# A change to a kernel

A Trainium2 kernel in Tile. Each change is traced through the code before it is run; then its result is given, and at the end why.

## The inputs

From the reference program:

~~~python
D_MODEL = 1024
BATCH = 1
SEQ = 512
DEPTH = 1
GDN_HEADS = 8
GDN_HEAD_DIM = 128
GDN_WIDTH = GDN_HEADS * GDN_HEAD_DIM
GDN_CHUNK = 64
CONV_K = 5
DIL_GROUPS = ((128, 1), (512, 4), (2048, 16))
DIL_N_GROUPS = 3
DIL_HEADS_PER_GROUP = 4
DIL_HEADS = DIL_N_GROUPS * DIL_HEADS_PER_GROUP
DIL_HEAD_DIM = 128
DIL_WIDTH = DIL_HEADS * DIL_HEAD_DIM
DIL_OUT_WIDTH = DIL_HEADS_PER_GROUP * DIL_HEAD_DIM
DIL_BLOCK = 64
REL_BUCKETS = 32
REL_MAX_DIST = 1024
D_FF = 4 * D_MODEL
EPS = 1e-6
NEG = -1e30
C_QA = 0
C_KA = C_QA + GDN_WIDTH
C_VA = C_KA + GDN_WIDTH
C_ZA = C_VA + GDN_WIDTH
C_AF = C_ZA + GDN_WIDTH
C_AB = C_AF + GDN_HEADS
C_BF = C_AB + GDN_HEADS
C_BB = C_BF + GDN_HEADS
C_QB = C_BB + GDN_HEADS
C_KB = C_QB + DIL_WIDTH
C_VB = C_KB + DIL_WIDTH
C_GA = C_VB + DIL_WIDTH
C_GB = C_GA + D_MODEL
IN_COLS = C_GB + D_MODEL
GRID_W = 64
HEAD_DIM = 64
RWKV_HEADS = 8
RWKV_WIDTH = RWKV_HEADS * HEAD_DIM
DECAY_RANK = 64
ICLR_RANK = 64
GATE_RANK = 128
NA_HEADS = 8
N_GROUPS = 4
def setup_inputs(seed=0):
    out = dict(first_inputs(seed))
    for name, value in second_inputs(seed + 1).items():
        if name != "x":
            out[name + "_2"] = value
    return out
def setup_inputs(seed=0):
    import zlib
    import numpy as np
    out = dict(_drawn_inputs(seed))
    spreads = {}
    factors = {'norm1_g_2': 5.305,
     'w_up_f_2': 3.574,
     'w_up_b_2': 3.596,
     'k_a_2': 2.777,
     'lnx_g_2': 64.0,
     'lnx_b_2': 64.0,
     'q_gain_2': 25.886,
     'k_gain_2': 27.119,
     'rpb_2': 31.662,
     'b_gate_2': 25.955,
     'norm2_g_2': 11.932,
     'b_router_group_2': 64.0,
     'b_router_expert_2': 28.2,
     'k_k_2': 7.341}
    for name, (base, spread) in spreads.items():
        noise = np.random.default_rng([zlib.crc32(name.encode()), seed]).standard_normal(out[name].shape)
        drawn = base * np.exp(spread * noise) if base else spread * noise
        out[name] = __import__('jax').numpy.asarray(drawn.astype(out[name].dtype))
    for name, factor in factors.items():
        out[name] = (out[name] * factor).astype(out[name].dtype)
    return out
~~~

## The kernel

This version passes the check below. Parts that the changes do not touch are left out, as marked.

~~~python
import math
from contextlib import ExitStack
import numpy as np
import concourse.bass as bass
import concourse.tile as tile
from concourse import mybir
F32 = mybir.dt.float32
F32R = mybir.dt.float32r
BF = mybir.dt.bfloat16
I32 = mybir.dt.int32
AF = mybir.ActivationFunctionType
OP = mybir.AluOpType
AX = mybir.AxisListType
PSUM = bass.MemoryType.PSUM
P = 128
S = 512
D = 1024
NH = 8
NEG = -1e30
class Ctx:
    def __init__(self, tc, a, stack):
        self.tc, self.nc, self.a = tc, tc.nc, a
        nc = self.nc
        self.cp = stack.enter_context(tc.tile_pool(name="consts", bufs=1))
        self.wp = stack.enter_context(tc.tile_pool(name="weights", bufs=3))
        self.pp = stack.enter_context(tc.tile_pool(name="psum", bufs=1, space=PSUM))
        self.sm = stack.enter_context(tc.tile_pool(name="small", bufs=4))
# ... lines 28 to 34 left out
        nc.vector.tensor_copy(self.identr, self.ident)
# ... lines 36 to 41 left out
        with tc.tile_pool(name="s8", bufs=1) as p:
# ... lines 43 to 46 left out
    def ps(self, tag, shape=(P, 512)):
        bufs = {"pj": 2, "pa": 3, "pb": 3}[tag]
        return self.pp.tile(list(shape), F32, name=tag, tag=tag, bufs=bufs)
    def wload(self, src, pool=None, bufs=None, rawp=None, rbufs=None, eng=None):
        nc = self.nc
        raw = (rawp or self.wp).tile([P, 1024], F32, name="wraw", bufs=rbufs)
        nc.sync.dma_start(raw, src)
        pool = pool or self.wp
        hi = pool.tile([P, 1024], F32R, name="whi", bufs=bufs)
        lo = pool.tile([P, 1024], F32R, name="wlo", bufs=bufs)
        nc.scalar.copy(hi, raw)
# ... lines 58 to 66 left out
        mm(ps, lh, rh, start=start, stop=False)
        mm(ps, lh, rl, start=False, stop=False)
        mm(ps, ll, rh, start=False, stop=stop)
    def proj(self, ps, w, act, nk=8):
        hi, lo = w
        hh, hl = act
        for k in range(nk):
            s = slice(k * P, (k + 1) * P)
            self.mm3(ps, hi[:, s], lo[:, s], hh[:, k], hl[:, k], k == 0, k == nk - 1)
    def rsqrt_small(self, v, n, rows=P):
        nc, sm = self.nc, self.sm
        t = sm.tile([P, n], I32, name="rs_i")
        nc.vector.tensor_scalar(t[:rows], v.bitcast(I32), 1, None, op0=OP.logical_shift_right)
        y = sm.tile([P, n], I32, name="rs_y")
        nc.vector.tensor_scalar(y[:rows], t[:rows], -1.0, 1597463007.0, op0=OP.mult, op1=OP.add)
        y = y[:rows].bitcast(F32)
        for _ in range(3):
            u = sm.tile([P, n], F32, name="rs_u")
            nc.vector.tensor_mul(u[:rows], y, y)
            nc.vector.tensor_mul(u[:rows], u[:rows], v)
            nc.vector.tensor_scalar(u[:rows], u[:rows], -0.5, 1.5, op0=OP.mult, op1=OP.add)
            y2 = sm.tile([P, n], F32, name="rs_y2")
            nc.vector.tensor_mul(y2[:rows], y, u[:rows])
            y = y2[:rows]
        return y
    def rms_scalar(self, parts, n, eps, scale=1.0):
        nc, sm = self.nc, self.sm
        ss = sm.tile([P, 2], F32, name="ssq")
        for i, p in enumerate(parts):
            junk = self.jp.tile([P, 1024], BF, name="junk", bufs=1)
            nc.scalar.activation(junk[:, :p.shape[-1]], p, AF.Square, accum_out=ss[:, i:i + 1])
        v = sm.tile([P, 1], F32, name="msq")
        if len(parts) == 2:
            nc.vector.tensor_add(v, ss[:, 0:1], ss[:, 1:2])
            src = v
        else:
            src = ss[:, 0:1]
        v2 = sm.tile([P, 1], F32, name="msq2")
        nc.vector.tensor_scalar(v2, src, scale / n, eps, op0=OP.mult, op1=OP.add)
        return self.rsqrt_small(v2, 1)
    def to_T(self, xn, act, t, tag="pa"):
        nc = self.nc
        hh, hl = act
        for g in range(2):
            ps = self.ps(tag, (P, 4, P))
            for k in range(4):
                c = (4 * g + k) * P
                nc.tensor.transpose(ps[:, k], xn[:, c:c + P], self.ident)
            sl = (slice(None), slice(4 * g, 4 * g + 4), slice(t * P, t * P + P))
            nc.scalar.copy(hh[sl], ps)
            nc.vector.tensor_sub(hl[sl], ps, hh[sl].bitcast(F32))
    def bcast_row(self, pool, src, n=D):
# ... lines 119 to 121 left out
    def rows_parts(self, pool, rows, n=8):
# ... lines 123 to 125 left out
        nc.scalar.copy(rh, rows)
# ... lines 127 to 131 left out
    def token_mm(self, act, nk, srcs, rp, done, nres=4):
        hh, hl = act
        acc = [[self.ps(tag) for tag in tags] for tags in (("pa", "pa"), ("pa", "pb"), ("pb", "pb"), ("pj", "pj"))]
# ... lines 135 to 148 left out
CONST_PARTS = [("ident", 128), ("uf", 128), ("ub", 128), ("mask_f", 128), ("mask_b", 128),
               ("onehot8", 64), ("onehot2", 32), ("gram_f", 128), ("gram_b", 128)]
CONST_COLS = sum(w for _, w in CONST_PARTS)
def shape_constants():
# ... lines 153 to 163 left out
    gram = [np.concatenate([si < ti, si <= ti], axis=1).astype(f), np.concatenate([si > ti, si >= ti], axis=1).astype(f)]
    c = np.concatenate([np.eye(128, dtype=f), uf, ub, np.where(i >= j, f(0), neg), np.where(i <= j, f(0), neg),
                        oh.reshape(128, 64), oh2.reshape(128, 32)] + gram, axis=1)
# ... lines 167 to 174 left out
def norm_in(k, src, gain, act):
    nc = k.nc
    g = k.bcast_row(k.np_, gain)
    for t in range(4):
        x = k.np_.tile([P, D], F32, name="nx", bufs=4)
        nc.sync.dma_start(x, src[t * P:(t + 1) * P])
        r = k.rms_scalar([x], D, 1e-6)
        xn = k.np_.tile([P, D], F32, name="nxn", bufs=2)
        nc.vector.scalar_tensor_tensor(xn, x, r, g, op0=OP.mult, op1=OP.mult)
        k.to_T(xn, act, t)
def gdn_rows(k, act):
# ... lines 186 to 191 left out
    nc.scalar.copy(wh, wab)
    nc.vector.tensor_sub(wl, wab, wh.bitcast(F32))
    ps = k.ps("pj")
# ... lines 195 to 200 left out
    nc.scalar.activation(ea, col[:, 0:1], AF.Exp)
# ... lines 202 to 204 left out
    nc.scalar.activation(th, ps[:32], AF.Tanh, scale=0.5)
    z = tp.tile([32, S], F32, name="z32")
    nc.vector.tensor_scalar(z, ps[:32], col[:, 1:2], None, op0=OP.add)
    u = tp.tile([32, S], F32, name="u32")
    nc.vector.scalar_tensor_tensor(u, z, -1.0, z, op0=OP.mult, op1=OP.max)
    nc.scalar.activation(u, u, AF.Exp, scale=-1.0)
    w = tp.tile([32, S], F32, name="w32")
    nc.vector.tensor_scalar(w, u, 1.0, None, op0=OP.add)
    lw = tp.tile([32, S], F32, name="lw32")
    nc.scalar.activation(lw, w, AF.Ln)
    nc.vector.scalar_tensor_tensor(u, w, -1.0, u, op0=OP.add, op1=OP.subtract)
    nc.vector.tensor_sub(lw, lw, u)
    nc.vector.scalar_tensor_tensor(z, z, 0.0, lw, op0=OP.max, op1=OP.add)
    nc.vector.tensor_scalar(z, z, nea, None, op0=OP.mult)
    pt = k.ps("pa", (P, 2, 4, 32))
    for c in range(4):
        nc.tensor.transpose(pt[:, 0, c], z[:, c * P:(c + 1) * P], k.ident[:32, :32])
        nc.tensor.transpose(pt[:, 1, c], th[:, c * P:(c + 1) * P], k.ident[:32, :32])
    gt = tp.tile([P, 4, 32], F32, name="gtok")
    nc.vector.tensor_copy(gt, pt[:, 0])
    be = k.gk.tile([P, 4, 16], F32, name="beta")
    nc.vector.tensor_scalar(be, pt[:, 1, :, 16:32], 0.5, 0.5, op0=OP.mult, op1=OP.add)
    nbe = k.gk.tile([P, 4, 16], F32, name="nbeta")
    nc.vector.tensor_scalar_mul(nbe, be, -1.0)
    pc = k.ps("pa", (P, 2, 4, 8))
# ... lines 230 to 234 left out
    nc.scalar.activation(neg, pc, AF.Exp)
    nc.vector.tensor_scalar_mul(neg, neg, -1.0)
    rows = []
    for d in range(2):
        pr = k.ps("pb")
        for c in range(4):
            nc.tensor.matmul(pr[:8, c * P:(c + 1) * P], gt[:, c, 8 * d:8 * d + 8], k.ub if d else k.uf,
# ... lines 242 to 244 left out
        nc.scalar.copy(rh, pr[:8])
        nc.vector.tensor_sub(rl, pr[:8], rh.bitcast(F32))
        rows.append((rh, rl))
    return be, nbe, ngc, neg, rows
def gdn_conv(k, act, tile_i, dst):
    nc, a = k.nc, k.a
    w = k.wload(a["w_in"][tile_i])
    ps = k.ps("pj")
# ... lines 253 to 255 left out
    nc.scalar.activation(acc, ps, AF.Copy, scale=cw[:, 2:3])
    for j in (0, 1, 3, 4):
        s = j - 2
        lo, hi = max(0, -s), S - max(0, s)
        nc.vector.scalar_tensor_tensor(acc[:, lo:hi], ps[:, lo + s:hi + s], cw[:, j:j + 1], acc[:, lo:hi],
                                       op0=OP.mult, op1=OP.add)
    th = k.gp.tile([P, S], F32, name="cth", bufs=2)
    nc.scalar.activation(th, acc, AF.Tanh, scale=0.5)
    nc.vector.scalar_tensor_tensor(dst, th, 1.0, acc, op0=OP.add, op1=OP.mult)
def gdn_prep(k, act, R):
# ... lines 266 to 268 left out
    be, nbe, ngc, neg, rows = R["rows"]
    R.update(be=be, neg=neg)
# ... lines 271 to 275 left out
    eg = k.gk.tile([P, 64], F32, name="eglast")
    sq_q = k.mid.tile([8, S], F32, name="ssq_q")
    R.update(kT=kT, zt=zt, el=el, eg=eg, sq_q=sq_q)
    spill_kv, spill_aq = R["spill_kv"], R["spill_aq"]
    ssq = k.ps("pb")
    for hg in range(2):
        hs = range(4 * hg, 4 * hg + 4)
        ssk = k.ps("pb")
        for h in hs:
            gdn_conv(k, act, 8 + h, kT[:, h])
            sq = k.gp.tile([P, S], F32, name="sq", bufs=1)
            nc.scalar.activation(sq, kT[:, h], AF.Square)
            nc.tensor.matmul(ssk[:8], k.onehot8[:, h * 8:h * 8 + 8], sq, start=h == 4 * hg, stop=h == 4 * hg + 3)
        rk = k.gp.tile([8, S], F32, name="rk")
        nc.scalar.activation(rk, ssk[:8], AF.Ln, bias=eps4)
        nc.scalar.activation(rk, rk, AF.Exp, scale=-0.5)
        rks = k.rows_parts(k.gp, rk)
        for h in hs:
# ... lines 294 to 296 left out
        for h in hs:
# ... lines 298 to 300 left out
            nc.scalar.activation(sq, qT, AF.Square)
# ... lines 302 to 305 left out
            for i, src in enumerate((kT[:, h], vT)):
                pt = k.ps("pb", (P, 4, P))
                for c in range(4):
                    nc.tensor.transpose(pt[:, c], src[:, c * P:(c + 1) * P], k.ident)
                nc.scalar.copy(kv[:, :, i], pt)
            nc.sync.dma_start(spill_kv[h], kv.rearrange("p c s x -> p (c s x)"))
            gk_ = k.ps("pa", (P, 4, P))
            gq_ = k.ps("pa", (P, 4, P))
# ... lines 314 to 319 left out
            for d in range(2):
                u0 = d * 32 + h * 4
                pb = k.ps("pa", (P, 4, P))
# ... lines 323 to 325 left out
                nc.scalar.activation(egt, pb, AF.Exp)
                last = 0 if d else P - 1
                nc.vector.tensor_copy(eg[:, u0:u0 + 4], egt[:, :, last])
                aq = k.gp.tile([P, 4, 2, P], F32, name="aq", bufs=2)
                nc.gpsimd.tensor_mul(aq[:, :, 1], qT.rearrange("p (c x) -> p c x", c=4), egt)
                for c in range(4):
                    nc.tensor.matmul(pb[:, c], k.identr, k.maskr["b" if d else "f"], start=False, stop=True,
                                     skip_group_check=True)
                e = k.gp.tile([P, 4, P], F32, name="edec", bufs=2)
                for c in range(4):
                    nc.scalar.activation(e[:, c], pb[:, c], AF.Exp, bias=ngc[:, d, c, h:h + 1])
# ... lines 337 to 342 left out
    nc.vector.tensor_scalar(sq_q, ssq[:8], 5.12e-4, 2.048e-9, op0=OP.mult, op1=OP.add)
def block_inverse(k, scr, scr2, write, read):
# ... lines 345 to 367 left out
    fl = lambda t, d: t[:, 32 * d:32 * d + 32].rearrange("p u x -> p (u x)")
# ... lines 369 to 373 left out
def merge32(k, zd, zdT, blk, zT64=None):
# ... lines 375 to 377 left out
    for half in range(2):
        us = range(16 * half, 16 * half + 16)
        ua = slice(16 * half, 16 * half + 16)
        py = k.ps("pa", (P, 16, 32))
        for d, pr in cases:
# ... lines 383 to 388 left out
        po = k.ps("pa", (P, 16, 32))
        for d, pr in cases:
# ... lines 391 to 394 left out
        for d, pr in cases:
# ... lines 396 to 399 left out
        pt = k.ps("pa", (P, 16, 32))
# ... lines 401 to 407 left out
def gdn_inverse(k, R):
# ... lines 409 to 424 left out
    def blk(r, d, us, c):
        us = slice(32 * d + us.start, 32 * d + us.stop) if isinstance(us, slice) else 32 * d + us
# ... lines 427 to 429 left out
    for q in range(4):
        us = range(8 * q, 8 * q + 8)
        py = k.ps("pa", (P, 8, 64))
# ... lines 433 to 438 left out
        po = k.ps("pa", (P, 8, 64))
# ... lines 440 to 447 left out
def gdn_chain(k, R):
    nc, hp = k.nc, k.hp
    kT, zt, el, eg, be, neg = (R[n] for n in ("kT", "zt", "el", "eg", "be", "neg"))
# ... lines 451 to 453 left out
    for step in range(4):
        for hg in range(2):
            for d in range(2):
# ... lines 457 to 469 left out
                    p1 = k.ps("pa", (P, 4, P))
# ... lines 471 to 476 left out
                p2 = k.ps("pa", (P, 4, P))
                vn = hp.tile([P, 4, P], F32, name="vnew", bufs=2)
                v2 = hp.tile([P, 4, P], F32, name="vnew2", bufs=2)
# ... lines 480 to 514 left out
        ps = k.ps("pj")
        k.proj(ps, w, act)
        th = k.fp.tile([P, S], F32, name="gth", bufs=3)
        nc.scalar.activation(th, ps, AF.Tanh, scale=0.5)
# ... lines 519 to 536 left out
    nc.scalar.activation(v, v, AF.Exp, scale=-0.5)
# ... lines 538 to 552 left out
        ps = k.ps("pj")
# ... lines 554 to 579 left out
            l0 = k.ps("pa", (P, 4, P))
            nc.tensor.matmul(l0.rearrange("p a b -> p (a b)"), qs[0][:, r], ks[0].rearrange("p a b -> p (a b)"),
                             start=True, stop=True)
            l1 = k.ps("pa", (P, 2, P))
# ... lines 584 to 626 left out
class Post:
# ... lines 628 to 631 left out
    def __call__(self, t, halves):
        k, nc, pool = self.k, self.k.nc, self.pool
        x = pool.tile([P, D], F32, name="px", bufs=self.bufs)
        nc.sync.dma_start(x, self.src[t * P:t * P + P])
        y = pool.tile([P, D], F32, name="py", bufs=self.bufs)
        hs = [slice(512 * h, 512 * h + 512) for h in range(2)]
# ... lines 638 to 678 left out
    ps = k.ps("pj")
    k.proj(ps, w, act)
    mu = k.mu[:, j]
    nc.scalar.activation(dst, ps, AF.Copy, scale=k.mu0[:, j:j + 1])
    nc.vector.scalar_tensor_tensor(dst[:, 1:], ps[:, :S - 1], mu[:, 0:1], dst[:, 1:], op0=OP.mult, op1=OP.add)
    nc.vector.scalar_tensor_tensor(dst[:, :S - 1], ps[:, 1:], mu[:, 1:2], dst[:, :S - 1], op0=OP.mult, op1=OP.add)
def rwkv_prep(k, act, R):
# ... lines 686 to 717 left out
        sq = gp.tile([P, S], F32, name="rt", bufs=7)
        nc.scalar.activation(sq, kT[:, j], AF.Square, scale=col[:, 4, j:j + 1])
        nc.tensor.matmul(ssk[:8], k.onehot2[:, 8 * j:8 * j + 8], sq, start=j == 0, stop=j == 3)
    rk = gp.tile([8, S], F32, name="rk")
    nc.scalar.activation(rk, ssk[:8], AF.Ln, bias=eps)
    nc.scalar.activation(rk, rk, AF.Exp, scale=-0.5)
    rks = k.rows_parts(gp, rk)
    bon = k.ps("pb")
    for j in range(4):
# ... lines 727 to 733 left out
        for d in range(2):
            hs = slice(64 * d, 64 * d + 64)
            t = lambda: gp.tile([P, S], F32, name="rt", bufs=7)
            v8 = lambda x: x.rearrange("p (c s) -> p c s", c=8)
            pw, pa = k.ps("pa"), k.ps("pa")
# ... lines 739 to 749 left out
            en = t()
# ... lines 751 to 771 left out
            gm = (k.gram_b if d else k.gram_f)[:, None, :].to_broadcast([P, 4, P])
# ... lines 773 to 777 left out
                    pg = k.ps("pa", (P, 4, P))
# ... lines 779 to 792 left out
        rr = gp.tile([P, S], F32, name="rt", bufs=7)
# ... lines 794 to 806 left out
    nc.scalar.activation(gl, gl, AF.Tanh, scale=0.5)
    nc.vector.tensor_scalar(gl, gl, 0.5, 0.5, op0=OP.mult, op1=OP.add)
def rwkv_inverse(k, R):
# ... lines 810 to 820 left out
    for q in range(4):
        for d in range(2):
            (nc.scalar.copy if q % 2 else nc.vector.tensor_copy)(zr[B32(q), d, :, cols(q)],
                                                               zd[B32(q), 32 * d:32 * d + 32])
    merge32(k, zd, zdT, lambda r, d, us, c: zr[B32(r), d, us, cols(c)])
def rwkv_chain(k, R):
# ... lines 827 to 829 left out
    for step in range(8):
        for d in range(2):
# ... lines 832 to 843 left out
            pg = k.ps("pa", (P, 4, 64))
# ... lines 845 to 852 left out
            pu = k.ps("pa", (P, 4, 64))
# ... lines 854 to 857 left out
            for e in range(2):
                nc.scalar.copy(vu[e][H[1 - e]], pu[H[1 - e]])
# ... lines 860 to 864 left out
            py = k.ps("pb", (P, 4, 64))
            for j in range(4):
                for e in range(2):
                    q = H[e]
                    if not first:
                        nc.tensor.matmul(py[q, j], st[q, d, j], ar[q, j, 1], start=True, stop=False)
                    nc.tensor.matmul(py[q, j], vu[e][:, j], mu[:, 2 * j + e, 1], start=first, stop=True)
            if step < 7:
                e4 = ec[:, d, c][:, :, None].to_broadcast([P, 4, 64])
# ... lines 874 to 879 left out
            if step < 4:
                nc.scalar.copy(y, py)
            else:
                nc.vector.tensor_add(y, y, py)
def rwkv_tail(k, R, ya):
# ... lines 885 to 891 left out
    sm = k.ps("pb")
# ... lines 893 to 898 left out
    for j in range(4):
# ... lines 900 to 903 left out
        nc.scalar.activation(sq, yT[:, j], AF.Square)
        nc.tensor.matmul(sv[:8], k.onehot2[:, 8 * j:8 * j + 8], sq, start=j == 0, stop=j == 3)
    var = tp.tile([8, S], F32, name="gvar")
    nc.scalar.activation(var, sv[:8], AF.Ln, bias=eps, scale=1.0 / 64)
    nc.scalar.activation(var, var, AF.Exp, scale=-0.5)
    vrows = k.rows_parts(tp, var)
    for j in range(4):
# ... lines 911 to 918 left out
        nc.vector.scalar_tensor_tensor(t, t, lnx[:, 1, j:j + 1], u, op0=OP.add, op1=OP.add)
# ... lines 920 to 922 left out
        nc.scalar.copy(ya[0][:, j], t)
        nc.vector.tensor_sub(ya[1][:, j], t, ya[0][:, j].bitcast(F32))
def na(k, act, yb):
# ... lines 926 to 931 left out
    for j in range(4):
        qk = []
        for i in range(2):
# ... lines 935 to 938 left out
            nc.scalar.copy(x, ps)
            sq = qp.tile([P, S], F32, name="nasq", bufs=1)
            nc.scalar.activation(sq, ps, AF.Square)
            ss = k.ps("pb")
            nc.tensor.matmul(ss[:8], k.onehot2[:, 0:8], sq, start=True, stop=True)
            r = qp.tile([8, S], F32, name="nar", bufs=1)
            nc.scalar.activation(r, ss[:8], AF.Ln, bias=eps, scale=1.0 / 64)
            nc.scalar.activation(r, r, AF.Exp, scale=-0.5)
            pb = k.ps("pb")
            k.bcast(pb, 8, k.rows_parts(qp, r))
            if i == 0:
                t = qp.tile([P, S], F32, name="nasq", bufs=1)
                nc.vector.scalar_tensor_tensor(t, x, gain[:, 0:1], pb, op0=OP.mult, op1=OP.mult)
                nc.scalar.copy(x.rearrange("p (b r x) -> p r b x", b=4, r=8),
# ... lines 953 to 957 left out
        ps = k.ps("pj")
        k.proj(ps, w, act)
        vw = qp.tile([P, 4, 8, 32], F32, name="navw")
        pr = ps.rearrange("p (r c) -> p r c", c=64)
        for b, c0 in enumerate((0, 8, 24, 32)):
            nc.scalar.copy(vw[:, b], pr[:, :, c0:c0 + 32])
        vt = qp.tile([P, 4, 2, P], F32, name="navt", bufs=2)
        for b2 in range(2):
            pt = k.ps("pb", (P, 2, 2, P))
            for b in range(2):
                for h in range(2):
                    nc.tensor.transpose(pt[:, b, h], vw[:, 2 * b2 + b, 4 * h:4 * h + 4].rearrange("p r c -> p (r c)"),
                                        k.ident)
            nc.scalar.copy(vt[:, 2 * b2:2 * b2 + 2], pt)
        po = k.ps("pj", (P, 4, 8, 16))
        for e in range(2):
# ... lines 974 to 976 left out
            for b2 in range(2):
                pl = k.ps("pa", (P, 2, 256))
                for b in range(2):
                    c0 = (0, 8, 24, 32)[2 * b2 + b]
                    nc.tensor.matmul(pl[:, b], qk[0][q, (2 * b2 + b) * P:(2 * b2 + b) * P + P],
# ... lines 982 to 984 left out
                nc.vector.tensor_add(L, pl, tab[:, b2:b2 + 2])
                mx = k.sm.tile([P, 2], F32, name="namx")
                nc.vector.reduce_max(mx, L, axis=AX.X)
                nc.vector.tensor_scalar_mul(mx, mx, -1.0)
                su = k.sm.tile([P, 2], F32, name="nasu")
                for b in range(2):
                    nc.scalar.activation(L[:, b], L[:, b], AF.Exp, bias=mx[:, b:b + 1], accum_out=su[:, b:b + 1])
                nc.vector.reciprocal(su, su)
# ... lines 993 to 995 left out
                for x in range(4):
                    nc.tensor.transpose(pt[:, x], L[:, x // 2, P * (x % 2):P * (x % 2) + P], k.ident)
                pts = qp.tile([P, 4, P], F32, name="napt", bufs=2)
                nc.scalar.copy(pts, pt)
# ... lines 1000 to 1006 left out
        nc.scalar.copy(yh, pv)
        nc.vector.tensor_sub(yl, pv, yh.bitcast(F32))
def gates2(k, act, spill_g):
# ... lines 1010 to 1013 left out
    for j in range(16):
        w = k.wload(k.a["w_in_2"][27 + j])
        ps = k.ps("pj")
        k.proj(ps, w, act)
        th = k.fp.tile([P, S], F32, name="gth", bufs=3)
        nc.scalar.activation(th, ps, AF.Tanh, scale=0.5, bias=hb[:, j:j + 1])
        nc.sync.dma_start(spill_g[j], th)
def merge2(k, ya, yb, spill_g, m):
    nc = k.nc
    for j in range(8):
        hi, lo = k.wload(k.a["w_o_2"][j])
        g = []
        for x, y in ((0, ya), (1, yb)):
# ... lines 1027 to 1031 left out
            nc.vector.scalar_tensor_tensor(t, t, 1.0, ps, op0=OP.add, op1=OP.mult)
            g.append(t)
        nc.gpsimd.tensor_add(g[0], g[0], g[1])
        nc.scalar.copy(m[0][:, j], g[0])
        nc.vector.tensor_sub(m[1][:, j], g[0], m[0][:, j].bitcast(F32))
NE = 32
SLOT = 64
MORE = S - SLOT
class Route:
    def __init__(self, k, pool, x1, h_d, xs):
        self.__dict__.update(k=k, pool=pool, x1=x1, h_d=h_d, xs=xs)
# ... lines 1043 to 1045 left out
        nc.sync.dma_start(self.wr, a["w_router"])
        self.br = pool.tile([P, 36], F32, name="br")
        b = a["b_router"]
        nc.sync.dma_start(self.br, bass.AP(tensor=b.tensor, offset=b.offset, ap=[[0, P], [1, 36]]))
        kp = k.mk
        self.cm = kp.tile([P, MOE_COLS], F32, name="cmoe")
        nc.sync.dma_start(self.cm, a["c_moe"])
        o = 0
        for name, w in MOE_PARTS:
            setattr(self, name, self.cm[:, o:o + w])
            o += w
        self.A = kp.tile([P, 4, NE], F32, name="Asum")
        self.At = kp.tile([P, 2, 4, NE], F32, name="Atok")
        self.rank = kp.tile([P, 2, 4], F32, name="rank")
        self.pos = kp.tile([P, 2, 4], I32, name="pos")
        self.exp = kp.tile([P, 2, 4], F32, name="eid")
        self.wgt = kp.tile([P, 2, 4], F32, name="wgt")
# ... lines 1063 to 1161 stand in the diff
        k, nc = self.k, self.k.nc
        pc = k.ps("pa")
        for t in range(4):
            nc.tensor.matmul(pc[:1, :NE], self.ones[:, :1], self.A[:, t], start=t == 0, stop=t == 3)
        self.cnt = k.mk.tile([1, NE], I32, name="cnt")
        nc.vector.tensor_copy(self.cnt, pc[:1, :NE])
        mf = k.mk.tile([1, 1], F32, name="mostf")
        nc.vector.reduce_max(mf, pc[:1, :NE], axis=AX.X)
        m = k.mk.tile([1, 1], I32, name="most")
        nc.vector.tensor_copy(m, mf)
        return m
def gather_T(k, pool, h_d, idx, n):
    nc = k.nc
    xg = pool.tile([P, D], F32, name="xg", bufs=2)
    nc.gpsimd.indirect_dma_start(out=xg[:n], out_offset=None, in_=h_d,
                                 in_offset=bass.IndirectOffsetOnAxis(ap=idx, axis=0))
    xh = pool.tile([P, 8, P], F32R, name="xgh", bufs=2)
    xl = pool.tile([P, 8, P], F32R, name="xgl", bufs=2)
    for g in range(2):
        ps = k.ps("pb", (P, 4, P))
        for c in range(4):
            nc.tensor.transpose(ps[:, c, :n], xg[:n, (4 * g + c) * P:(4 * g + c + 1) * P], k.ident[:n, :n])
        s = slice(4 * g, 4 * g + 4)
        nc.scalar.copy(xh[:, s, :n], ps[:, :, :n])
        nc.vector.tensor_sub(xl[:, s, :n], ps[:, :, :n], xh[:, s, :n].bitcast(F32))
    return xh, xl
def expert(k, pool, x, sl, gu, dn, dst):
# ... lines 1189 to 1191 left out
    for b in range(4):
        hi, lo = k.eload(gu[b], b == 1)
        for c in range(2):
            kc, cs = 2 * b + c, slice(512 * c, 512 * c + 512)
            k.mm3(ph[:SLOT], xh[:, kc, sl], xl[:, kc, sl], hi[:, cs], lo[:, cs], kc == 0, kc == 7)
    th = pool.tile([SLOT, 256], F32, name="eth", bufs=2)
    nc.scalar.activation(th, ph[:SLOT, 0:256], AF.Tanh, scale=0.5)
    nc.vector.scalar_tensor_tensor(th, th, 1.0, ph[:SLOT, 0:256], op0=OP.add, op1=OP.mult)
    nc.vector.tensor_mul(th, th, ph[:SLOT, 256:512])
    pt = k.ps("pb", (P, 2, SLOT))
    for c in range(2):
        nc.tensor.transpose(pt[:, c], th[:, c * P:c * P + P], k.ident[:SLOT, :SLOT])
    hh = pool.tile([P, 2, SLOT], F32R, name="ehh", bufs=2)
    hl = pool.tile([P, 2, SLOT], F32R, name="ehl", bufs=2)
    nc.scalar.copy(hh, pt)
    nc.vector.tensor_sub(hl, pt, hh.bitcast(F32))
    po = [k.ps("pa"), k.ps("pa")]
    for c in range(2):
        hi, lo = k.eload(dn[c], c == 1)
        for h in range(2):
            hs = slice(512 * h, 512 * h + 512)
            k.mm3(po[h][:SLOT], hh[:, c], hl[:, c], hi[:, hs], lo[:, hs], c == 0, c == 1)
    y = pool.tile([SLOT, D], F32, name="ey", bufs=2)
    nc.scalar.copy(y[:, 0:512], po[0][:SLOT])
    nc.vector.tensor_copy(y[:, 512:], po[1][:SLOT])
    nc.sync.dma_start(dst, y)
def combine(k, rt, y_d, pos, wgt, t):
    nc = k.nc
    x = rt.xs[:, t]
    for i in range(2):
        y = k.ep.tile([P, D], F32, name="xg", bufs=2)
        nc.gpsimd.indirect_dma_start(out=y, out_offset=None, in_=y_d,
                                     in_offset=bass.IndirectOffsetOnAxis(ap=pos[:, i, t:t + 1], axis=0))
        nc.vector.scalar_tensor_tensor(x, y, wgt[:, i, t:t + 1], x, op0=OP.mult, op1=OP.add)
def moe_rest(k, rt, h_d, idx_d, y_o):
    nc, a, tc, pool = k.nc, k.a, k.tc, k.ep
    for r in range(1, 8):
        ix = pool.tile([P, 16], I32, name="ixo", bufs=2)
        rt.lists(SLOT * r, ix)
        for h in range(2):
            nc.sync.dma_start(idx_d[r].rearrange("(q h) s -> h s q", h=2)[h], ix[64 * h:64 * h + 64])
    cnt_d = tc.dram_tile([1, NE], I32, name="cnt_d")
    nc.sync.dma_start(cnt_d, rt.cnt)
    z = pool.tile([P, D], F32, name="xg", bufs=2)
    nc.vector.memset(z, 0.0)
    with tc.For_i(0, NE * MORE // P) as b:
        nc.sync.dma_start(y_o[bass.ds(b * P, P)], z)
    with tc.For_i(0, NE) as e:
# ... lines 1240 to 1242 left out
        with tc.If(cv > SLOT):
            with tc.For_i(1, 8) as r:
                with tc.If(cv > r * SLOT):
                    ix = pool.tile([SLOT, 1], I32, name="ix1")
                    nc.sync.dma_start(ix, idx_d[bass.ds(r, 1), bass.ds(e, 1)].rearrange("a b s -> s (a b)"))
                    x = gather_T(k, pool, h_d, ix, SLOT)
                    wgu = a["w_gu"][bass.ds(e, 1)]
                    wdn = a["w_dn"][bass.ds(e, 1)]
                    expert(k, pool, x, slice(0, SLOT), [wgu[:, b].rearrange("a p x -> (a p) x") for b in range(4)],
                           [wdn[:, b].rearrange("a p x -> (a p) x") for b in range(2)],
                           y_o[bass.ds(e * MORE + r * SLOT - SLOT, SLOT)])
    w = pool.tile([P, 2, 4], F32, name="wgtB")
    nc.vector.tensor_sub(w, rt.wgt, rt.wgtA)
    p = pool.tile([P, 2, 4], F32, name="posB")
    nc.vector.tensor_scalar(p, rt.rank, -float(SLOT), 0.0, op0=OP.add, op1=OP.max)
    pi = pool.tile([P, 2, 4], I32, name="posBi")
    nc.vector.scalar_tensor_tensor(pi, rt.exp, float(MORE), p, op0=OP.mult, op1=OP.add)
    for t in range(4):
        combine(k, rt, y_o, pi, w, t)
def moe(k, rt, h_d, y_d, idx_d, y_o, out):
    nc, a, tc = k.nc, k.a, k.tc
# ... lines 1264 to 1269 stand in the diff
        for h in range(2):
            e = 2 * q + h
            expert(k, pool, x, slice(64 * h, 64 * h + 64), a["w_gu"][e], a["w_dn"][e],
                   y_d[e * SLOT:e * SLOT + SLOT])
    m = nc.values_load(most, min_val=0, max_val=S)
    with tc.If(m > SLOT):
        moe_rest(k, rt, h_d, idx_d, y_o)
    for t in range(4):
        combine(k, rt, y_d, rt.pos, rt.wgtA, t)
        nc.sync.dma_start(out[t * P:t * P + P], rt.xs[:, t])
MOE_PARTS = [("us", 128), ("slot", 128), ("eid", 32), ("desc", 8), ("tokid", 4)]
MOE_COLS = sum(w for _, w in MOE_PARTS)
def moe_constants():
    j, i = np.arange(128)[:, None], np.arange(128)[None, :]
    one = np.ones((128, 1), np.float32)
    return np.ascontiguousarray(np.concatenate([
        (j < i), one * (i % 64), one * np.arange(32), one * (8 - np.arange(8)),
        j + 128 * np.arange(4)[None, :]], axis=1).astype(np.float32))
def block1(k, a, pool, dram, tap, new_act, x_mid, x_1, acc_d, stop):
    tc, nc = k.tc, k.nc
    act = new_act()
    with pool("n_in") as k.np_, pool("jk") as k.jp:
        norm_in(k, a["x"], a["ln_mix_pre"], act)
    R = dict(spill_kv=dram("spill_kv", (8, P, 1024)), spill_aq=dram("spill_aq", (2, 8, P, 1024)),
# ... lines 1294 to 1296 left out
    k.mid, k.fp = (mix.enter_context(pool(n)) for n in ("mid", "fill"))
# ... lines 1298 to 1319 left out
    obp = mix.enter_context(pool("ob"))
# ... lines 1321 to 1324 left out
    with pool("mrg", "right") as mp:
# ... lines 1326 to 1331 left out
        with pool("res") as k.rp, pool("post") as pp, pool("jk") as k.jp:
# ... lines 1333 to 1338 left out
    with pool("ff") as k.ffp, pool("res") as k.rp, pool("post") as pp, pool("jk") as k.jp:
# ... lines 1340 to 1344 left out
    if stop == "b1":
        tap("x1", x_1)
        return
    return act
def program(tc, a, out, taps=None, stop=None, start2=None):
    nc = tc.nc
    with ExitStack() as stack:
        k = Ctx(tc, a, stack)
# ... lines 1353 to 1356 left out
        def pool(name, side="left"):
            return tc.tile_pool(name=name, bufs=1, side=side, reuse_waits="tile")
        def dram(name, shape):
            return tc.dram_tile(list(shape), F32, name=name)
        hs = stack.enter_context(ExitStack())
        hpool = hs.enter_context(pool("hT"))
        def new_act():
            return hpool.tile([P, 8, S], F32R, name="hh"), hpool.tile([P, 8, S], F32R, name="hl")
        x_mid, x_1, acc_d = (dram(n, (S, D)) for n in ("x_mid", "x_1", "acc_d"))
        if start2 is not None:
            act = new_act()
            with pool("n_in") as k.np_, pool("jk") as k.jp:
# ... lines 1369 to 1374 left out
        b2 = stack.enter_context(ExitStack())
        R = dict(sp_ar=dram("sp_ar", (2, 8, P, 4, P)), sp_mu=dram("sp_mu", (2, 8, P, 8, P)),
                 sp_kb=dram("sp_kb", (2, 8, P, 8, 64)), sp_v=dram("sp_v", (S, 512)),
                 scr=dram("scr_2", (2, 64, 2, 32, 32)), scr2=dram("scr2_2", (2, 64, 2, 32, 32)))
        rk = stack.enter_context(ExitStack())
        k.gk = rk.enter_context(pool("rkeep"))
# ... lines 1381 to 1387 left out
        yap = b2.enter_context(pool("ya", "right"))
# ... lines 1389 to 1392 left out
                rwkv_inverse(k, R)
            with pool("rchain") as k.hp:
                rwkv_chain(k, R)
            with pool("rtail") as k.tp:
                rwkv_tail(k, R, ya)
            tap("ya", ya[0].bitcast(F32))
            gates2(k, act, spill_g2)
        rk.close()
        with pool("na", "right") as k.qp:
            na(k, act, yb)
        hs.close()
        tap("yb", yb[0].bitcast(F32))
        if stop == "na":
            return
        h_d, y_d = dram("h_d", (S, D)), dram("y_d", (NE * SLOT, D))
        y_o = dram("y_o", (NE * MORE, D))
        idx_d = tc.dram_tile([8, NE, SLOT], I32, name="idx_d")
# ... lines 1410 to 1416 stand in the diff
                merge2(k, ya, yb, spill_g2, m)
            b2.close()
            with pool("res2", "right") as k.rp, pool("route", "right") as rp, pool("jk", "right") as k.jp:
                rt = Route(k, rp, x_1, h_d, xs)
                k.token_mm(m, 8, [a["w_out_2"][j] for j in range(8)], k.rp, rt)
        if stop == "mix2":
            for t in range(4):
                nc.sync.dma_start(taps["x2"][t * P:t * P + P], xs[:, t])
            return
        with pool("experts", "right") as k.ep:
            moe(k, rt, h_d, y_d, idx_d, y_o, out)
def layout(i):
    f = np.float32
    A = dict(shape_constants())
    g = lambda n: np.ascontiguousarray(i[n])
    A["x"] = g("x").reshape(S, D)
    A["ln_mix_pre"] = g("ln_mix_pre").reshape(D)
    w = i["w_in"][0]
    A["w_in"] = lay_T(np.concatenate([w[:, :4096], w[:, 4128:]], axis=1))
    A["w_ab"] = np.ascontiguousarray(w[:, 4096:4128].reshape(8, 128, 32).transpose(1, 0, 2).reshape(128, 256))
    zer = np.zeros(16, f)
    A["ab_cols"] = np.ascontiguousarray(np.stack([
        np.concatenate([i["a_log_f"][0], i["a_log_b"][0], zer]),
        np.concatenate([i["dt_bias_f"][0], i["dt_bias_b"][0], zer])], axis=1))
    A["conv_w"] = np.ascontiguousarray(i["conv_w"][0].reshape(5, 24, 128).transpose(2, 1, 0))
    for n in ("ln_mix_post", "ln_mlp_pre", "ln_mlp_post", "norm1_g_2"):
        A[n] = g(n).reshape(D)
# ... lines 1444 to 1452 left out
    A["mu_2"] = np.ascontiguousarray(np.stack([i["mu_prev_2"][0], i["mu_next_2"][0]], 1).reshape(15, 128, 2).transpose(1, 0, 2))
    A["rwkv_cols"] = np.ascontiguousarray(np.stack(
        [i[n + "_2"][0].reshape(4, 128) for n in ("w0_f", "w0_b", "a0_f", "a0_b", "k_k", "k_a", "r_k")]).transpose(2, 0, 1))
    A["rwkv_up"] = np.ascontiguousarray(np.stack([
        np.concatenate([i["w_up_f_2"][0], i["w_up_b_2"][0]], 0),
        np.concatenate([i["a_up_f_2"][0], i["a_up_b_2"][0]], 0)], 1))
    A["qk_gain"] = np.ascontiguousarray(np.stack([np.tile(i["q_gain_2"][0], 2), np.tile(i["k_gain_2"][0], 2)], 1))
    A["b_gate_2"] = np.ascontiguousarray(i["b_gate_2"][0].reshape(16, 128).T)
    A["na_tab"] = na_tables(i["rpb_2"][0])
    A["w_o_2"] = np.ascontiguousarray(np.concatenate([lay_T(i["w_o_rwkv_2"][0]), lay_T(i["w_o_na_2"][0])], axis=2))
    A["w_out_2"] = g("w_out_2").reshape(8, 128, 1024)
    A["norm2_g_2"] = g("norm2_g_2").reshape(D)
# ... lines 1465 to 1468 left out
    A["w_gu"] = np.ascontiguousarray(np.concatenate([i["w_gate_e_2"][0], i["w_up_e_2"][0]], axis=2)
                                     .reshape(32, 4, 2, 128, 512).transpose(0, 1, 3, 2, 4).reshape(32, 4, 128, 1024))
    A["w_dn"] = g("w_down_e_2").reshape(32, 2, 128, 1024)
    A["lnx_2"] = np.ascontiguousarray(np.stack([i[n][0].reshape(4, 128) for n in ("lnx_g_2", "lnx_b_2")]).transpose(2, 0, 1))
# ... lines 1473 to 1493 left out
def na_tables(rpb):
    q, kk = np.arange(128), np.arange(256)
    r, rk = (q // 16)[:, None], (kk // 32)[None, :]
    out = np.empty((8, 128, 3, 256), np.float32)
    for x, (b, c0) in enumerate(((0, 0), (1, 8), (3, 32))):
# ... lines 1499 to 1501 left out
        out[:, :, x] = np.where(ok, rpb[:, rk - r + 7, np.clip(ck - cq + 15, 0, 30)], np.float32(NEG))
    return out
def kernel(**inputs):
# ... lines 1505 to 1510 left out
    out = nc.dram_tensor("out", (S, D), F32, kind="ExternalOutput").ap()
# ... lines 1512 to 1514 left out
    return r.results[0]["out"].reshape(1, S, D)
~~~

## The check

Each version is built for the chip and then run in the instruction-level simulator with its race detector on. The run must end, and the outputs must be finite and agree with the reference within bounds. A version can fail by a data race, a semaphore race, a deadlock, NaN or inf, wrong values, a read of memory that it has not written, or a refusal by the build. The simulator fills memory that was never written with NaN and refuses most reads of bytes that still belong to an earlier tile. Tile gives a tile its slot at its first write; tiles of one tag take their slots in the order in which the code first writes them, while other ready work may be reordered; a deadlock over slots is found when the kernel is built.

## Change 1, to the kernel above

~~~diff
--- before.py
+++ after.py
@@ -1063,99 +1063,111 @@
         self.wgtA = kp.tile([P, 2, 4], F32, name="wgtA")
         self.ones = kp.tile([P, P], F32, name="ones")
         nc.vector.memset(self.ones, 1.0)
-    def first_max(self, v, n, desc, tag):
-        nc, sm = self.k.nc, self.k.sm
-        m = sm.tile([P, 1], F32, name=tag + "m")
-        nc.vector.reduce_max(m, v, axis=AX.X)
-        s = sm.tile([P, 8], F32, name=tag + "s")
-        nc.vector.scalar_tensor_tensor(s[:, :n], v, m, desc, op0=OP.is_equal, op1=OP.mult)
-        f = sm.tile([P, 1], F32, name=tag + "f")
-        nc.vector.reduce_max(f, s[:, :n], axis=AX.X)
-        o = sm.tile([P, 8], F32, name=tag + "o")
-        nc.vector.tensor_scalar(o[:, :n], s[:, :n], f, None, op0=OP.is_equal)
-        return m, o[:, :n]
+        self.ss = pool.tile([P, 4], F32, name="ssq4")
+        self.lg = pool.tile([P, 4, 36], F32, name="lg")
+        self.ys = [pool.tile([P, D], F32, name="py", bufs=4) for _ in range(4)]
     def __call__(self, t, halves):
-        k, nc, pool, sm = self.k, self.k.nc, self.pool, self.k.sm
+        k, nc, pool = self.k, self.k.nc, self.pool
         ts = slice(t * P, t * P + P)
-        x1 = pool.tile([P, D], F32, name="px", bufs=2)
+        x1 = pool.tile([P, D], F32, name="px", bufs=1)
         nc.sync.dma_start(x1, self.x1[ts])
-        x = self.xs[:, t]
+        x, y = self.xs[:, t], self.ys[t]
+        hT = pool.tile([P, 8, P], F32, name="hT4", bufs=1)
         for h in range(2):
             hs = slice(512 * h, 512 * h + 512)
             nc.vector.scalar_tensor_tensor(x[:, hs], halves[h], 0.5, x1[:, hs], op0=OP.mult, op1=OP.add)
-        r = k.rms_scalar([x], D, 1e-6)
-        y = pool.tile([P, D], F32, name="py", bufs=2)
-        nc.vector.scalar_tensor_tensor(y, x, r, self.g, op0=OP.mult, op1=OP.mult)
-        nc.sync.dma_start(self.h_d[ts], y)
-        hT = pool.tile([P, 8, P], F32, name="hT4", bufs=2)
-        for g in range(2):
+            nc.vector.tensor_mul(y[:, hs], x[:, hs], self.g[:, hs])
             ps = k.ps("pa", (P, 4, P))
             for c in range(4):
-                nc.tensor.transpose(ps[:, c], y[:, (4 * g + c) * P:(4 * g + c + 1) * P], k.ident)
-            (nc.vector.tensor_copy if g else nc.scalar.copy)(hT[:, 4 * g:4 * g + 4], ps)
+                nc.tensor.transpose(ps[:, c], y[:, (4 * h + c) * P:(4 * h + c + 1) * P], k.ident)
+            nc.scalar.copy(hT[:, 4 * h:4 * h + 4], ps)
+        junk = k.jp.tile([P, 1024], BF, name="junk", bufs=1)
+        nc.scalar.activation(junk, x, AF.Square, accum_out=self.ss[:, t:t + 1])
         pl = k.ps("pa")
         for c in range(8):
             nc.tensor.matmul(pl[:, :36], hT[:, c], self.wr[:, c], start=c == 0, stop=c == 7)
-        lg = sm.tile([P, 36], F32, name="lg")
-        nc.vector.tensor_add(lg, pl[:, :36], self.br)
-        gm, og = self.first_max(lg[:, 0:4], 4, self.desc[:, 4:8], "g")
-        ngm = sm.tile([P, 1], F32, name="ngm")
-        nc.vector.tensor_scalar_mul(ngm, gm, -1.0)
-        eg = sm.tile([P, 4], F32, name="eg")
-        sg = sm.tile([P, 1], F32, name="sg")
-        nc.scalar.activation(eg, lg[:, 0:4], AF.Exp, bias=ngm, accum_out=sg)
-        em = sm.tile([P, 4, 8], F32, name="em")
-        og3 = og[:, :, None].to_broadcast([P, 4, 8])
-        nc.vector.tensor_mul(em, lg[:, 4:36].rearrange("p (g e) -> p g e", g=4), og3)
-        en = sm.tile([P, 8], F32, name="en")
-        nc.vector.reduce_sum(en, em.rearrange("p g e -> p e g"), axis=AX.X)
+        nc.vector.tensor_copy(self.lg[:, t], pl[:, :36])
+        if t == 3:
+            self.choose()
+    def first_max(self, v, n, desc, tag):
+        nc, sm = self.k.nc, self.k.sm
+        m = sm.tile([P, 4], F32, name=tag + "m")
+        nc.vector.reduce_max(m, v, axis=AX.X)
+        s = sm.tile([P, 4, 8], F32, name=tag + "s")[:, :, :n]
+        nc.vector.tensor_tensor(s, v, m[:, :, None].to_broadcast([P, 4, n]), op=OP.is_equal)
+        nc.vector.tensor_mul(s, s, desc[:, None, :].to_broadcast([P, 4, n]))
+        f = sm.tile([P, 4], F32, name=tag + "f")
+        nc.vector.reduce_max(f, s, axis=AX.X)
+        o = sm.tile([P, 4, 8], F32, name=tag + "o")[:, :, :n]
+        nc.vector.tensor_tensor(o, s, f[:, :, None].to_broadcast([P, 4, n]), op=OP.is_equal)
+        return m, o
+    def choose(self):
+        k, nc, sm, lg = self.k, self.k.nc, self.k.sm, self.lg
+        v = sm.tile([P, 4], F32, name="msq4")
+        nc.vector.tensor_scalar(v, self.ss, 1.0 / D, 1e-6, op0=OP.mult, op1=OP.add)
+        r = k.rsqrt_small(v, 4)
+        nc.vector.tensor_mul(lg, lg, r[:, :, None].to_broadcast([P, 4, 36]))
+        nc.vector.tensor_add(lg, lg, self.br[:, None, :].to_broadcast([P, 4, 36]))
+        for t in range(4):
+            nc.scalar.activation(self.ys[t], self.ys[t], AF.Copy, scale=r[:, t:t + 1])
+            nc.sync.dma_start(self.h_d[t * P:t * P + P], self.ys[t])
+        gv = lg[:, :, 0:4]
+        gm, og = self.first_max(gv, 4, self.desc[:, 4:8], "g")
+        og4 = og[:, :, :, None].to_broadcast([P, 4, 4, 8])
+        em = sm.tile([P, 4, 4, 8], F32, name="em")
+        nc.vector.tensor_mul(em, lg[:, :, 4:36].rearrange("p t (g e) -> p t g e", g=4), og4)
+        en = sm.tile([P, 4, 8], F32, name="en")
+        nc.vector.reduce_sum(en, em.rearrange("p t g e -> p t e g"), axis=AX.X)
         v1, o1 = self.first_max(en, 8, self.desc, "e")
-        e2 = sm.tile([P, 8], F32, name="e2")
+        e2 = sm.tile([P, 4, 8], F32, name="e2")
         nc.vector.scalar_tensor_tensor(e2, o1, NEG, en, op0=OP.mult, op1=OP.add)
         v2, o2 = self.first_max(e2, 8, self.desc, "f")
-        nv = sm.tile([P, 1], F32, name="nv")
-        nc.vector.tensor_scalar_mul(nv, v1, -1.0)
-        ex = sm.tile([P, 1], F32, name="ex")
-        nc.scalar.activation(ex, v2, AF.Exp, bias=nv)
-        den = sm.tile([P, 1], F32, name="den")
-        nc.vector.scalar_tensor_tensor(den, ex, 1.0, sg, op0=OP.add, op1=OP.mult)
-        nc.vector.tensor_scalar_mul(den, den, 2.0)
-        nc.vector.reciprocal(self.wgt[:, 0, t:t + 1], den)
-        nc.vector.tensor_mul(self.wgt[:, 1, t:t + 1], self.wgt[:, 0, t:t + 1], ex)
-        A = [sm.tile([P, 4, 8], F32, name=f"A{i}") for i in range(2)]
+        A = sm.tile([P, 2, 4, 32], F32, name="Aone")
+        A5 = A.rearrange("p i t (g e) -> p i t g e", g=4)
         for i, o in enumerate((o1, o2)):
-            nc.vector.tensor_mul(A[i], og3, o[:, None, :].to_broadcast([P, 4, 8]))
-        fl = [x.rearrange("p g e -> p (g e)") for x in A]
-        nc.vector.tensor_add(self.A[:, t], fl[0], fl[1])
-        pr = k.ps("pa")
-        for t2 in range(t):
-            nc.tensor.matmul(pr[:, :NE], self.ones, self.A[:, t2], start=t2 == 0, stop=False)
-        nc.tensor.matmul(pr[:, :NE], self.us, self.A[:, t], start=t == 0, stop=True)
-        for i in range(2):
-            jk = sm.tile([P, NE], F32, name="jk")
-            nc.vector.tensor_mul(jk, fl[i], pr[:, :NE])
-            rk = self.rank[:, i, t:t + 1]
-            nc.vector.reduce_sum(rk, jk, axis=AX.X)
-            jk = sm.tile([P, NE], F32, name="jk")
-            nc.vector.tensor_mul(jk, fl[i], self.eid)
-            ei = self.exp[:, i, t:t + 1]
-            nc.vector.reduce_sum(ei, jk, axis=AX.X)
-            pf = sm.tile([P, 1], F32, name="pf")
-            nc.vector.tensor_scalar(pf, rk, SLOT - 1.0, None, op0=OP.min)
-            nc.vector.scalar_tensor_tensor(self.pos[:, i, t:t + 1], ei, float(SLOT), pf, op0=OP.mult, op1=OP.add)
-            w = self.wgt[:, i, t:t + 1]
-            nc.vector.scalar_tensor_tensor(self.wgtA[:, i, t:t + 1], rk, float(SLOT), w, op0=OP.is_lt, op1=OP.mult)
-            nc.vector.tensor_scalar(self.At[:, i, t], fl[i], self.tokid[:, t:t + 1], None, op0=OP.mult)
+            nc.vector.tensor_mul(A5[:, i], og4, o[:, :, None, :].to_broadcast([P, 4, 4, 8]))
+        nc.vector.tensor_add(self.A, A[:, 0], A[:, 1])
+        pr = k.ps("pa")[:, :4 * NE].rearrange("p (t e) -> p t e", t=4)
+        nc.tensor.matmul(pr, self.us, self.A, start=True, stop=False)
+        for t in range(3):
+            nc.tensor.matmul(pr[:, t + 1:], self.ones, self.A[:, t:t + 1].to_broadcast([P, 3 - t, NE]),
+                             start=False, stop=t == 2, skip_group_check=True)
+        nc.vector.tensor_mul(self.At, A, self.tokid[:, None, :, None].to_broadcast([P, 2, 4, NE]))
+        jk = sm.tile([P, 2, 4, NE], F32, name="jk")
+        nc.vector.tensor_mul(jk, A, pr[:, None].to_broadcast([P, 2, 4, NE]))
+        nc.vector.reduce_sum(self.rank, jk, axis=AX.X)
+        def rest():
+            d = sm.tile([P, 4, 4], F32, name="gd")
+            nc.vector.tensor_sub(d, gv, gm[:, :, None].to_broadcast([P, 4, 4]))
+            nc.scalar.activation(d, d, AF.Exp)
+            sg = sm.tile([P, 4], F32, name="sg")
+            nc.vector.reduce_sum(sg, d, axis=AX.X)
+            ex = sm.tile([P, 4], F32, name="ex")
+            nc.vector.tensor_sub(ex, v2, v1)
+            nc.scalar.activation(ex, ex, AF.Exp)
+            den = sm.tile([P, 4], F32, name="den")
+            nc.vector.scalar_tensor_tensor(den, ex, 1.0, sg, op0=OP.add, op1=OP.mult)
+            nc.vector.tensor_scalar_mul(den, den, 2.0)
+            nc.vector.reciprocal(self.wgt[:, 0], den)
+            nc.vector.tensor_mul(self.wgt[:, 1], self.wgt[:, 0], ex)
+            jk = sm.tile([P, 2, 4, NE], F32, name="jk")
+            nc.vector.tensor_mul(jk, A, self.eid[:, None, None, :].to_broadcast([P, 2, 4, NE]))
+            nc.vector.reduce_sum(self.exp, jk, axis=AX.X)
+            pf = sm.tile([P, 2, 4], F32, name="pf")
+            nc.vector.tensor_scalar(pf, self.rank, SLOT - 1.0, None, op0=OP.min)
+            nc.vector.scalar_tensor_tensor(self.pos, self.exp, float(SLOT), pf, op0=OP.mult, op1=OP.add)
+            nc.vector.scalar_tensor_tensor(self.wgtA, self.rank, float(SLOT), self.wgt, op0=OP.is_lt, op1=OP.mult)
+        self.rest = rest
     def lists(self, base, dst):
         k, nc = self.k, self.k.nc
         pi = k.ps("pa")
-        n = 0
-        for i in range(2):
-            for t in range(4):
-                b = k.sm.tile([P, P], F32, name="onerank")
-                nc.vector.tensor_scalar(b, self.slot, float(base), self.rank[:, i, t:t + 1], op0=OP.add, op1=OP.is_equal)
-                nc.tensor.matmul(pi[:, :NE], b, self.At[:, i, t], start=n == 0, stop=n == 7)
-                n += 1
+        for t in range(4):
+            b = k.sm.tile([P, 2, P], F32, name="onerank", bufs=2)
+            nc.vector.scalar_tensor_tensor(b, self.slot[:, None, :].to_broadcast([P, 2, P]), float(base),
+                                           self.rank[:, :, t:t + 1].to_broadcast([P, 2, P]),
+                                           op0=OP.add, op1=OP.is_equal)
+            for i in range(2):
+                nc.tensor.matmul(pi[:, :NE], b[:, i], self.At[:, i, t], start=t + i == 0, stop=t + i == 4)
         for h in range(2):
             nc.vector.tensor_copy(dst[64 * h:64 * h + 64], pi[64 * h:64 * h + 64, h:NE:2])
     def most(self):
@@ -1264,6 +1276,7 @@
     pool = k.ep
     idx = k.mk.tile([P, 16], I32, name="idx")
     rt.lists(0, idx)
+    rt.rest()
     most = rt.most()
     for q in range(16):
         x = gather_T(k, pool, h_d, idx[:, q:q + 1], P)
@@ -1410,7 +1423,7 @@
         k.er = stack.enter_context(pool("eraw"))
         k.mk = stack.enter_context(pool("moe_keep"))
         xs = k.mk.tile([P, 4, D], F32, name="x2")
-        k.sm = stack.enter_context(tc.tile_pool(name="small_moe", bufs=2))
+        k.sm = stack.enter_context(tc.tile_pool(name="small_moe", bufs=1))
         with pool("mrg2") as mp:
             m = (mp.tile([P, 8, S], F32R, name="mh"), mp.tile([P, 8, S], F32R, name="ml"))
             with pool("brb2", "right") as k.bp:
~~~

### Trace

1. The diff, in order.
 - `Route.__init__`: adds `ss` [P,4], `lg` [P,4,36] and four `py` tiles (bufs=4) in the `route` pool.
 - `__call__`: `px` and `hT4` drop to one buffer. Each half is scaled by `g`, transposed through "pa" and copied out. Unnormalised logits go to `lg[:, t]`, square sums to `ss`.
 - `first_max`: batched over four token tiles, names tag+"m", "s", "f", "o".
 - `choose`: runs at t == 3; normalises `lg` and `ys`, stores `h_d`, builds `A`, `At`, ranks in PSUM "pa", and defines `rest`.
 - `lists`: `onerank` becomes [P,2,P] with bufs=2.
 - `moe`: calls `rt.rest()` after `rt.lists(0, idx)`.
 - `program`: `small_moe` goes from bufs=2 to bufs=1.

2. `route` space. Before, `px`, `py`, `hT4` held two slots of 4096 bytes each, 24576 bytes. Now they hold 4096 + 16384 + 4096 = 24576 bytes, plus 576 bytes for `lg` and 16 for `ss` before padding. `small_moe` gains tiles of at most 1024 bytes but loses its second slots. Growth is small; the space question closes.

3. PSUM slots in `__call__`. "pa" has three slots, and `token_mm` places its accumulators for t=0 in "pa","pa" and the first of t=1 in "pa". Can the new transposes starve? For h=0, `scalar_tensor_tensor(x[:, hs], halves[0], ...)` is the last printed reader of `halves[0]`, and only then is `ps` written. For h=1, `halves[1]` is likewise read before the second `ps`. `pl` can take a slot once `nc.scalar.copy(hT[...], ps)` has freed one. Nothing waits in a ring in the printed lines; the body of `token_mm` is left out.

4. Algebra of the deferred norm. `y = x*g`, logits are `(x*g)@wr`, then times `r` and plus `br`: this equals the former `(x*r*g)@wr + br`. The writes of `lg[:, t]` and `ss[:, t:t+1]` cover t=0..3 before `choose` reads them. `self.ys[t]` keeps four live tiles in four slots, first written in the order 0,1,2,3. The ScalarE copy in place with a [P,1] scale is an ordinary operand form. Closes.

5. `rsqrt_small(v, 4)` under the new pool. `self.sm` is `k.sm`, which is now `tile_pool(name="small_moe", bufs=1)`. None of its `sm.tile` calls passes `bufs`, so each name has one slot.
 - `rs_i`: written once, read once.
 - `rs_y`: written once, read in trip 0 only.
 - `rs_u`: trip 1 writes a new `u` by `tensor_mul(u[:rows], y, y)`. The trip 0 `u` was last read by the trip 0 product into `y2`, which precedes it. Free in time.
 - `rs_y2`: trip 0 takes the only slot with `nc.vector.tensor_mul(y2[:rows], y, u[:rows])`, where `y` is `rs_y`. Then `y = y2[:rows]`.

6. Trip 1 of the same loop. `y2 = sm.tile(..., name="rs_y2")` names a second tile of that tag. Its first write is `tensor_mul(y2[:rows], y, u[:rows])`, in which `y` is the trip 0 `y2`. Could the old tile be released earlier? Its readers are `tensor_mul(u[:rows], y, y)` and this very product. Release follows all accessors, so the old slot becomes free only after the product has executed. The product cannot be placed until `rs_y2` has a free slot. Slots: 1; held: 1; needed: 1 more. The instruction waits on its own completion. With bufs=2, trip 1 used slot 1 and trip 2 got slot 0 back, since trip 0's tile has no reader after trip 1. That was the reason the earlier pool built.

7. Is the site really reached with this pool? `k.sm` is reassigned before `Route(k, rp, x_1, h_d, xs)` is made, and `choose` runs from `__call__` at t == 3 and calls `k.rsqrt_small(v, 4)`. The method fetches `self.sm` at call time. The loop always runs three trips. No printed line restores a deeper pool. The ring stands independent of data and schedule.

8. Other single-slot tags in `choose`. The name "em" belongs both to the [P,4,4,8] product and to `first_max(..., "e")`'s `m`. The product is last read by the `reduce_sum` into `en`, and `m` is written from `en`, so the one slot is free by then. `v1` stays live into `rest`, and nothing later takes "em". "jk" is written in `choose`, reduced into `rank`, and written again in `rest`: no overlap. `gm`, `og`, `v2` and `o1` each have their own names ("gm", "go", "fm", "eo"). No second ring here.

9. Rank matmuls. `pr` is 4*32 = 128 columns. The `us` product with `start=True` covers them all. t=0 adds `A[0]` to tiles 1..3, t=1 adds `A[1]` to 2..3, t=2 adds `A[2]` to 3 with `stop`. That reproduces the former prefix sum. The Trainium skill's "PSUM — Partial Sum Buffer" states that a matmul without `first_mm` adds where the bit is set, and the opening product sets all these columns. `tensor_mul(jk, A, pr...)` has a single PSUM input, as that page requires of VectorE.

10. `lists`. `(slot + base) == rank` gives both one-hot sets in `b`. `start` holds at t=0,i=0 only; `t + i == 4` holds at t=3,i=1 only, the last of eight. Correct.

11. `rest` reads `gv`, a view of `lg` in the `route` pool, after that pool's `with` has ended and inside `experts`. `wgt`, `exp`, `pos`, `wgtA` and `rank` are in `moe_keep`, and `A`, `v1`, `v2` in `small_moe`. Could `experts` tiles overwrite `lg` first? `idx` is in `moe_keep`, and `gather_T`'s first `xg` write comes after `rt.rest()` in code order. How the builder treats a read after its pool has closed is not shown, so this remains a possible second fault and not a proven one.

12. Weighing. The lone `rs_y2` slot gives a self-wait on every schedule and is found when slots are assigned during the build. The late read of `lg` is only possible. The forecast is that the build stops on a slot deadlock at the second Newton trip in `choose`.

Verdict before the run: it deadlocks (chance of passing: 4 in 100).

### Result

The version deadlocked.

~~~text
DeadlockException: Deadlock detected!
Tile wraw_15361 (needed by I-15362, InstDMACopy from kernel.py::53) is waiting for a slot of tag 'wraw' (without tag= or offset=, a tile's tag is its name) of pool 'eraw' (bufs=8); all of that tag's slots are held by wraw_15161, wraw_15173, wraw_15197, wraw_15222, wraw_15251, wraw_15263, wraw_15287, wraw_15312.
Tile whi_15326 (needed by I-15328, InstTensorCopy from kernel.py::57) is waiting for a slot of tag 'whi' (without tag= or offset=, a tile's tag is its name) of pool 'weights' (bufs=3); all of that tag's slots are held by whi_15187, whi_15236, whi_15277.
Tile wraw_15475 (needed by I-15476, InstDMACopy from kernel.py::53) is waiting for a slot of tag 'wraw' (without tag= or offset=, a tile's tag is its name) of pool 'weights' (bufs=3); all of that tag's slots are held by wraw_15324, wraw_15385, wraw_15434.
Tile rs_y2_15018 (needed by I-15019, InstTensorTensor from kernel.py::89) is waiting for a slot of tag 'rs_y2' (without tag= or offset=, a tile's tag is its name) of pool 'small_moe' (bufs=1); all of that tag's slots are held by rs_y2_15012.
If the tiles on a line above must be live at the same time, raise bufs= for their tag or give some of them another tag.
  line 1525, in kernel: with tile.TileContext(nc) as tc:
~~~

## Why change 1 failed

Another version passed the same check. Against the failing version:

~~~diff
--- before.py
+++ after.py
@@ -85,7 +85,7 @@
             nc.vector.tensor_mul(u[:rows], y, y)
             nc.vector.tensor_mul(u[:rows], u[:rows], v)
             nc.vector.tensor_scalar(u[:rows], u[:rows], -0.5, 1.5, op0=OP.mult, op1=OP.add)
-            y2 = sm.tile([P, n], F32, name="rs_y2")
+            y2 = sm.tile([P, n], F32, name="rs_y2", bufs=2)
             nc.vector.tensor_mul(y2[:rows], y, u[:rows])
             y = y2[:rows]
         return y
@@ -1064,6 +1064,8 @@
         self.ones = kp.tile([P, P], F32, name="ones")
         nc.vector.memset(self.ones, 1.0)
         self.ss = pool.tile([P, 4], F32, name="ssq4")
+        self.before = pool.tile([P, 4, NE], F32, name="before")
+        nc.vector.memset(self.before[:, 0], 0.0)
         self.lg = pool.tile([P, 4, 36], F32, name="lg")
         self.ys = [pool.tile([P, D], F32, name="py", bufs=4) for _ in range(4)]
     def __call__(self, t, halves):
@@ -1128,10 +1130,11 @@
             nc.vector.tensor_mul(A5[:, i], og4, o[:, :, None, :].to_broadcast([P, 4, 4, 8]))
         nc.vector.tensor_add(self.A, A[:, 0], A[:, 1])
         pr = k.ps("pa")[:, :4 * NE].rearrange("p (t e) -> p t e", t=4)
+        nc.vector.tensor_copy(self.before[:, 1], self.A[:, 0])
+        for t in (1, 2):
+            nc.vector.tensor_add(self.before[:, t + 1], self.before[:, t], self.A[:, t])
         nc.tensor.matmul(pr, self.us, self.A, start=True, stop=False)
-        for t in range(3):
-            nc.tensor.matmul(pr[:, t + 1:], self.ones, self.A[:, t:t + 1].to_broadcast([P, 3 - t, NE]),
-                             start=False, stop=t == 2, skip_group_check=True)
+        nc.tensor.matmul(pr, self.ones, self.before, start=False, stop=True)
         nc.vector.tensor_mul(self.At, A, self.tokid[:, None, :, None].to_broadcast([P, 2, 4, NE]))
         jk = sm.tile([P, 2, 4, NE], F32, name="jk")
         nc.vector.tensor_mul(jk, A, pr[:, None].to_broadcast([P, 2, 4, NE]))
~~~

The deciding line of the message is that `rs_y2_15018`, needed by I-15019 (an InstTensorTensor), waits for a slot of tag `rs_y2` in pool `small_moe` (bufs=1), and the only slot is held by `rs_y2_15012`.

The change set `tc.tile_pool(name="small_moe", bufs=1)` and made `choose` call `k.rsqrt_small(v, 4)`. Trip 0 of its loop writes the first `y2` and sets `y = y2[:rows]`. Trip 1 creates another `rs_y2`, first written by `nc.vector.tensor_mul(y2[:rows], y, u[:rows])`, which also reads the old tile. One slot is held and one more is needed. The old tile is released only after all its accessors, and the blocked product is one of them.

The rule comes from the language's release of a tile after its last accessor, and the message confirms it. In the passing kernel the same loop lines were protected by `bufs=2` on `small_moe`: trip 2 reuses the slot of trip 0.

The `wraw` and `whi` lines, in pools `eraw` and `weights`, are likely weight loads queued up behind the stalled router; the message does not link them.

Hunk 1, `name="rs_y2", bufs=2`, removes the cycle: old and new value can both be live. Hunks 2 and 3 replace the three broadcast matmuls with a `before` sum and do not touch this tag.

On a chip. The build stops while the instructions are being ordered, so no program exists and nothing reaches a chip.

The trace in hindsight. Steps 5 to 7 decided it: one slot for `rs_y2`, a product that reads the old tile while first writing the new one, and a call that certainly uses `small_moe`. The message names the same tag, pool and slot count. One phrase of step 2 is too broad: `small_moe` does not lose all its second slots, since `onerank` keeps two by its own `bufs=2`; the forecast does not rest on it. Recounted, the rest holds: 24576 bytes before and after in step 2, 128 columns in step 9, the stop at t=3, i=1 in step 10. Step 3 left the body of `token_mm` open, and said so. The doubt of step 11, the late read of `gv`, stands in the passing version too, since `rest` is unchanged there, and the check accepts it. That version replaced the broadcast matmuls of step 9, so no run tests their values: not run.

To carry over. When a pool's default `bufs` drops to 1, look in every helper that allocates from it for a loop whose new tile is first written by an instruction that reads the previous tile of the same tag; such a tag needs two slots.
